# A change to a kernel

A Trainium2 kernel in raw Bass. Each change is traced through the code before it is run; then its result is given, and at the end why.

## The inputs

From the reference program:

~~~python
D_MODEL = 1024
BATCH = 1
SEQ = 256
DEPTH = 1
HEAD_DIM = 64
RWKV_HEADS = 8
RWKV_WIDTH = RWKV_HEADS * HEAD_DIM
MOBA_HEADS = 8
MOBA_WIDTH = MOBA_HEADS * HEAD_DIM
DECAY_LORA = 64
AAA_LORA = 64
GATE_LORA = 160
MOBA_BLOCK = 256
MOBA_TOPK = 3
Q_CHUNK = 64
ROT_DIM = HEAD_DIM // 4
ROPE_THETA = 500000.0
D_FF = 2816
CONV_WIDTH = 3
NORM_EPS = 1e-6
GN_EPS = 64e-5
N_BRANCH = 2
RWKV_IN = 3 * RWKV_WIDTH + DECAY_LORA + AAA_LORA + GATE_LORA
MOBA_IN = 3 * MOBA_WIDTH
GATE_IN = N_BRANCH * D_MODEL
IN_COLS = RWKV_IN + MOBA_IN + GATE_IN
DEPTH_2 = 2
CHUNK = 64
Q_BLOCK = 128
N_MIXERS = 2
N_HEADS = 16
D_ATT = N_HEADS * HEAD_DIM
SSM_GROUP = 16
D_SSM = D_MODEL
N_GROUPS = D_SSM // SSM_GROUP
STATE = 64
_FF_RAW = -(-8 * D_MODEL // 3)
D_FF_2 = -(-_FF_RAW // 256) * 256
N_FOX = (DEPTH_2 + 1) // 2
N_S5 = DEPTH_2 // 2
EPS = 1e-6
DT_MIN = 1e-3
DT_MAX = 1e-1
_drawn_inputs = setup_inputs
def setup_inputs(seed=0):
    out = dict(first_inputs(seed))
    for name, value in second_inputs(seed + 1).items():
        if name != "x":
            out[name + "_2"] = value
    return out
def setup_inputs(seed=0):
    import zlib
    import numpy as np
    out = dict(_drawn_inputs(seed))
    spreads = {}
    factors = {'w_decay_up': 5.408,
     'rwkv_ln_g': 5.681,
     'rwkv_ln_b': 4.033,
     'q_norm_g': 8.0,
     'k_norm_g': 8.0,
     'ffn_conv_b': 3.472,
     'fox_q_gain_2': 4.602,
     'fox_k_gain_2': 4.59,
     's5_lam_re_2': 8.0,
     's5_c_re_2': 2.684,
     's5_c_im_2': 2.681,
     'mix_post_gain_2': 2.981,
     'ffn_pre_gain_2': 2.71,
     'ffn_post_gain_2': 3.9}
    for name, (base, spread) in spreads.items():
        noise = np.random.default_rng([zlib.crc32(name.encode()), seed]).standard_normal(out[name].shape)
        drawn = base * np.exp(spread * noise) if base else spread * noise
        out[name] = jnp.asarray(drawn.astype(out[name].dtype))
    for name, factor in factors.items():
        out[name] = (out[name] * factor).astype(out[name].dtype)
    return out
~~~

## The kernel

This version passes the check below. Parts that the changes do not touch are left out, as marked.

~~~python
from contextlib import ExitStack
import numpy as np
import concourse.bass as bass
from concourse import mybir
ALU = mybir.AluOpType
ACT = mybir.ActivationFunctionType
F32 = mybir.dt.float32
F32R = mybir.dt.float32r
BF16 = mybir.dt.bfloat16
I32 = mybir.dt.int32
AX = mybir.AxisListType.X
P = 128
S = 256
# ... lines 14 to 113 left out
def order_of_work():
# ... lines 115 to 145 left out
    def stream(name, nk, acts, after=None, banks=None):
# ... lines 147 to 150 left out
        def use(n, kp, j, sub, done):
# ... lines 152 to 154 left out
            emit("product", name, n, k, j, banks[j].name, acts.name, acts.k0, first, last, done,
                 both_sides(acts.tok[k])[j], banks[j].free if first else ())
# ... lines 157 to 220 left out
    def to_acts(src, ready, acts, nk, gain=None, k0=0, extra=(), kbs=None):
        for kb in kbs or range(nk // 2):
            b, p, k = bank(), new(), k0 + 2 * kb
            emit("to_acts", p, src, kb, acts.name, acts.k0 + k, gain and (gain[0], gain[1] + k), b.name, b.free,
                 [kb_of(ready[j], kb) for j in range(2)], extra)
            acts.tok[k] = acts.tok[k + 1] = ("lo_of", p, 1)
            if gain is not None:
                acts.tok[k] = ("lo_of", p, 0)
# ... lines 229 to 247 left out
    def flat(ready):
        return tuple(e for part in ready for e in part) if isinstance(ready, list) else (ready,)
# ... lines 250 to 260 left out
    def take(dst, name, j, c0, w, func, b, extra=()):
        assert norm["tok"] is not None
        emit("take", dst, name, j, c0, w, func, b.name, norm["tok"], extra)
# ... lines 264 to 292 left out
    def heads_T(src, dst, nt_, ready, gain=None, extra=(), kbs=None):
# ... lines 294 to 299 left out
        return tuple(toks)
# ... lines 301 to 352 left out
    def take_z(name, dst, w, mu0):
        tiles = [(i, min(P, w - i * P)) for i in range((w + P - 1) // P)]
        done = ()
        for kb in range(0, len(tiles), 2):
# ... lines 357 to 360 left out
            zb_free[ib] = tuple(("z", name, kb, sub) for sub in range(n))
# ... lines 362 to 461 left out
    attention("m", 8, qk_t, tuple(("take", "mv", j) for j in range(2)), fill)
# ... lines 463 to 545 left out
    def residual(stage, names, nk, acts, first, between=None):
# ... lines 547 to 549 left out
        banks = whole(stream(names[0], nk, acts))
# ... lines 551 to 554 left out
        whole(stream(names[1], nk, acts, {(0, TAIL - 1): lambda b_: add(1, 0, b_), (1, 1): lambda b_: first(),
# ... lines 556 to 562 left out
    def conv_tiles(i, n, a_dst, a_name, ca, b_dst, b_name, cb):
        held = {}
        def across(u):
            held[u] = (bank(), bank())
            for part, b, dst, name, c0 in ((0, held[u][0], a_dst, a_name, ca), (1, held[u][1], b_dst, b_name, cb)):
                b.held = True
                emit("conv_T", i, u, part, dst, name, c0, b.name, b.free)
# ... lines 570 to 608 left out
    x2_all = tuple(e for j in range(2) for c in range(2) for e in x2[j][c])
# ... lines 610 to 613 left out
    def postnorm(names, nk, acts, then=None, begun=None, beside_tail=lambda banks: None):
# ... lines 615 to 633 left out
        banks = whole(begun or stream(names[0], nk, acts))
# ... lines 635 to 638 left out
        banks = whole(stream(names[1], nk, acts, {(0, 0): beside_tail, (0, 1): biases, (0, TAIL - 1): half_way, (1, 2): lambda b_: first()}))
        take_in(1, 1, banks)
        close(1)
        gain_free[0] = tuple(("post_times", i, c, j) for c in range(2) for j in range(2))
        norm["h"] = tuple(("post", i, c, j) for c in range(2) for j in range(2))
# ... lines 644 to 671 left out
    def forget_gates():
# ... lines 673 to 678 left out
        emit("forget_mm", b.name, b.free, tuple(e for k in range(8) for e in both_sides(main.tok[k])))
# ... lines 680 to 765 left out
    fox_ready = tuple(qk_t) + (("forget_q",), ("forget_part", 2), ("chead",))
    attention("f", 16, fox_ready, tuple(("take", f"fv{c}", j) for c in range(2) for j in range(2)), step4, q_o)
# ... lines 768 to 772 left out
    x3_all = tuple(e for j in range(2) for c in range(2) for e in x3[j][c])
# ... lines 774 to 848 left out
    def drive(m_):
        bs = [bank() for _ in range(4)]
        emit("drive", m_, [b.name for b in bs], [b.free for b in bs], tuple(u_t[m_]))
# ... lines 852 to 859 left out
    def near(m_, banks):
# ... lines 861 to 889 left out
    emit("s5_scan", 0)
    near(0, si_banks)
    u_t[1].extend(heads_T("h", "uT", 8, us_ready, kbs=[2, 3]))
    emit("s5_add", 2)
    emit("s5_scan", 1)
    drive(1)
    emit("s5_add", 3)
    emit("s5_states", 0)
    emit("s5_scan", 2)
    emit("s5_states", 1)
    emit("s5_scan", 3)
    emit("s5_states", 2)
    emit("s5_states", 3)
    turn(4)
    emit("s5_add", 4)
    emit("s5_far", 0, [b.name for b in y_banks[0]])
    near(1, banks)
    turn(5)
    emit("s5_add", 5)
    turn(6)
    turn(7)
    split_next()
    parts(0)
    parts(1)
    emit("s5_scan", 4)
    emit("s5_add", 6)
    emit("s5_scan", 5)
    emit("s5_add", 7)
    emit("s5_states", 4)
    split_next()
    emit("s5_scan", 6)
    emit("s5_states", 5)
    sg = [stream("sg0", 8, main, banks=si_banks)]
    next(sg[0])
    next(sg[0])
    emit("s5_scan", 7)
    emit("s5_states", 6)
    b2 = [bank() for _ in range(2)]
    for b in b2:
        b.held = True
    sg.append(stream("sg1", 8, main, banks=b2))
    next(sg[1])
    emit("s5_states", 7)
    next(sg[1])
    emit("s5_far", 1, [b.name for b in y_banks[1]])
    parts(2)
    parts(3)
    def sigmoids(c, banks):
        for j in range(2):
            emit("glu_gate", c, j, banks[j].name)
            banks[j].free = (("glu_gate", c, j),)
            banks[j].held = False
    def gated(kb):
        b = bank()
        emit("glu", kb, b.name, b.free)
        b.free = (("glu_y", kb),)
        main.tok[2 * kb] = main.tok[2 * kb + 1] = ("glu_lo", kb)
    sigmoids(0, whole(sg[0]))
    next(sg[1])
    gated(0)
    gated(1)
    sigmoids(1, whole(sg[1]))
    soon.append(lambda: (gated(2), gated(3)))
    x5, second = postnorm(["so0", "so1"], 8, main, ("ffn_pre", 8))
    x6, _ = swiglu(1, second)
    for c in range(2):
        for j in range(2):
            emit("store", c, j, x6[j][c])
    return order
class Tiles:
    pass
def place(nc, ctx):
    t = Tiles()
    def sb(name, shape, dt=F32, stack=ctx):
        return stack.enter_context(nc.sbuf_tensor(name, shape, dt))
    t.st = sb("st", [P, 64])
    t.vec = sb("vec", [P, NVEC])
    with ExitStack() as s0:
        t.raw = [sb(f"raw{i}", [P, 1024], F32, s0) for i in range(NR)]
    t.wlo = [sb(f"wlo{i}", [P, 1024], F32R) for i in range(NR)]
# ... lines 970 to 976 stand in the diff
    t.eps = sb("eps", [P, 4])
    t.nt = sb("nt", [P, 4, 64])
    sb("to_a_multiple_of_512", [P, 16])
    t.bank = {}
    for kind in "wt":
        for i in range(4):
            t.bank[kind, i] = ctx.enter_context(nc.psum_tensor(f"{kind}ps{i}", [P, 512], F32))
    t.acts = {"a": (a_hi, a_lo)}
    with ExitStack() as s1:
        arena = sb("arena", [P, 101 * 256], F32, s1)
        def view(kb, n):
            at0 = int(round(kb * 256))
            return arena[:, at0:at0 + n]
        def halves(kb, n=1024):
            return view(kb, n).rearrange("p (j c) -> p j c", j=2)
        def quarters(kb, n=1024):
            return view(kb, n).rearrange("p (t s) -> p t s", t=4)
        t.yb, t.gates = halves(0), halves(4, 4096)
        t.mq, t.mk, t.mqT, t.mkT, t.mv = halves(4), halves(8), quarters(12), quarters(16), halves(20)
        t.mprob = [view(24, 384), view(25.5, 384)] + [sb(f"mprob{i}", [P, 384], F32, s1)[:, :] for i in (2, 3)]
        t.mprobT = [view(42, 384), sb("mprobT1", [P, 384], F32, s1)[:, :]]
        t.sq = view(30, 512)
        t.rt = view(32, 512).rearrange("p (a n) -> p a n", a=4)
        t.qkg = sb("qkg", [P, 4, 64], F32, s1)
        t.posi = sb("posi", [P, 2], I32, s1)
        t.rope = sb("rope", [P, 6, 2, 8], F32, s1)
        t.mrs = sb("mrs", [P, 32], F32, s1)
        t.mss = t.st[:, 8:40].rearrange("p (i j h) -> p i j h", i=2, j=2)
        t.mrr = t.mrs[:, :].rearrange("p (i j h) -> p i j h", i=2, j=2)
        t.zr, t.zk, t.zv = (quarters(52 + 4 * i) for i in range(3))
        t.lor = view(64, 768).rearrange("p (t s) -> p t s", t=3)
        t.zt = halves(67)
        t.zb = [view(kb, 514).rearrange("p (k s) -> p k s", k=2) for kb in (71, 73.25)]
        t.AR = t.h[:, :, :].rearrange("p j c -> p (j c)").rearrange("p (t c a s) -> p t c a s", t=4, c=2, a=2)
        t.btl, t.ktl = (view(kb, 1024).rearrange("p (t c s) -> p t c s", t=4, c=2) for kb in (28, 32))
        t.Vt = view(36, 1024).rearrange("p (c n) -> p c n", c=2)
        t.Bt, t.Kt = view(40, 512), view(42, 512)
        t.bon, t.gg = quarters(44), quarters(48)
        t.cs = view(76, 1032).rearrange("p (n s) -> p n s", n=8)
        t.Wp = view(80.25, 1032).rearrange("p (n s) -> p n s", n=8)
        t.Wn = view(84.5, 1024).rearrange("p (n s) -> p n s", n=8)
        t.av, t.kk, t.tm = quarters(88.5), quarters(92.5), quarters(96.5)
        t.wlora = view(36, 1024)
        t.wda, t.wgu = t.wlora[:, 0:512], t.wlora[:, 512:1024]
        t.wg2 = view(40, 512)[0:32, :]
        t.r8 = sb("r8", [8, S], F32, s1)
        t.fac = sb("fac", [P, 2, 4], F32, s1)
        t.mmx, t.mnb = sb("mmx", [P, 4, 2], F32, s1), sb("mnb", [P, 4, 2], F32, s1)
        t.msum = sb("msum", [P, 2, 8], F32, s1)
        t.wp1 = t.Wp[:, :, 1:P + 1].rearrange("p (t c) s -> p t c s", t=4)
        t.wp0 = t.Wp[:, :, 0:P].rearrange("p (t c) s -> p t c s", t=4)
        t.wn = t.Wn[:, :, :].rearrange("p (t c) s -> p t c s", t=4)
        t.Sm = view(52, 4096).rearrange("p (h a s) -> p h a s", h=8, a=4)
        t.TT = view(72, 1024).rearrange("p (h s) -> p h s", h=8)
        t.M1 = view(76, 512).rearrange("p (h s) -> p h s", h=8)
        t.Ao = [[view(kb, 512).rearrange("p (h s) -> p h s", h=4) for kb in pair] for pair in ((80, 82), (68, 70))]
        t.RU, t.U = view(84, 512), view(86, 512)
        t.S0 = view(88, 256).rearrange("p (t v) -> p t v", t=4)
# ... lines 1035 to 1041 stand in the diff
        t.aT = [sb(f"aT{i}", [P, 2, S], F32, s3) for i in range(2)]
        t.cv = [sb(f"cv{i}", [P, 2, S], F32, s3) for i in range(2)]
    t.gain = sb("gain0", [P, D])
    t.sqj = sb("sqj", [P, 512])
    with ExitStack() as s4:
        t.fq, t.fk, t.fv, t.fgt = (sb(name, [P, 2, D], F32, s4) for name in ("fq", "fk", "fv", "fgt"))
        t.wf = sb("wf", [P, 8, 16], F32, s4)
        t.wfh, t.wfl = sb("wfh", [P, 8, 8, 16], F32R, s4), sb("wfl", [P, 8, 8, 16], F32R, s4)
        t.fprob = [sb(f"fprob{i}", [P, 384], F32, s4)[:, :] for i in range(4)]
        t.fprobT = [sb(f"fprobT{i}", [P, 384], F32, s4)[:, :] for i in range(2)]
        t.fc = sb("fc", [16, 4, S], F32, s4)
        t.cqt = sb("cqt", [P, 2, 16], F32, s4)
        t.frs = sb("frs", [P, 2, 16], F32, s4)
        t.fmx, t.fnb = sb("fmx", [P, 4, 2], F32, s4), sb("fnb", [P, 4, 2], F32, s4)
        t.fgq = sb("fgq", [P, 1], F32, s4)
        t.cparts = sb("cparts", [P, S], BF16, s4)
        t.chead = sb("chead", [P, 16], BF16, s4)
        t.cone = sb("cone", [P, 16], F32, s4)
        t.fss, t.frr = sb("fss", [P, 64], F32, s4), sb("frr", [P, 64], F32, s4)
        t.fs4 = t.fss[:, :].rearrange("p (i j h) -> p i j h", i=2, j=2)
        t.fr4 = t.frr[:, :].rearrange("p (i j h) -> p i j h", i=2, j=2)
        t.fqT, t.fkT = sb("fqT", [P, 8, S], F32, s4), sb("fkT", [P, 8, S], F32, s4)
    with ExitStack() as s6:
        rot = sb("rot", [P, 4096], F32, s6)
        t.ct, t.stb = (rot[:, 2048 * i:2048 * i + 2048].rearrange("p (i j) -> p i j", i=32) for i in range(2))
        t.tmp512 = [rot[:, 512 * i:512 * i + 512] for i in range(4)]
        t.tmp1024 = [rot[:, 1024 * i:1024 * i + 1024].rearrange("p (k g) -> p k g", k=8) for i in range(4)]
        t.pr = sb("pr", [P, 16, 32], F32, s6)
        t.bt = [sb(f"bt{i}", [P, 8, 2, P], F32, s6) for i in range(4)]
        rdc = sb("rdc", [P, 1024], F32, s6)
        t.rd = [rdc[:, 512 * i:512 * i + 512] for i in range(2)]
        old = CON_AT["bones"]
        t.cc = [sb("cc0", [P, 32, 2, 16], F32, s6)] + [a.rearrange("p (i r c) -> p i r c", i=32, r=2) for a in (t.con[:, old:old + 1024], rdc[:, :])]
        t.bT = [a.rearrange("p (k r c) -> p k r c", k=2, r=2) for a in (t.con[:, old + 1024:old + 1536], t.sqj[:, :])]
        t.eye4 = t.con[:, old + 1536:old + 1568]
        t.skip = t.con[:, old + 1568:old + 1824].rearrange("p (k c) -> p k c", k=8)
# ... lines 1078 to 1086 stand in the diff
    t.sg = [t.h[:, :, 512 * i:512 * (i + 1)] for i in range(2)]
    t.src = {"x": t.x, "h": t.h, "yb": t.yb, "fq": t.fq, "fk": t.fk, "sg0": t.sg[0], "sg1": t.sg[1], "mq": t.mq, "mk": t.mk}
    t.dst = {"mq": t.mq, "mk": t.mk, "mv": t.mv, "zt": t.zt, "gates": t.gates, "at0": t.at[0], "at1": t.at[1], "sg0": t.sg[0], "sg1": t.sg[1],
             "fq": t.fq, "fk": t.fk, "fv": t.fv, "fgt": t.fgt, "h": t.h}
    t.turned = {"mqT": t.mqT, "mkT": t.mkT, "fqT": t.fqT, "fkT": t.fkT, "uT": t.uT}
    t.z = {"lor": t.lor, "zk": t.zk, "zr": t.zr, "zv": t.zv}
    return t
def vcol(t, name, i=0, rows=P):
    return t.vec[0:rows, VEC_AT[name] + i:VEC_AT[name] + i + 1]
def vcols(t, name, n):
    return t.vec[:, VEC_AT[name]:VEC_AT[name] + n]
def const(t, name, n):
    return t.con[:, CON_AT[name]:CON_AT[name] + n]
def heads(ap, n):
    return ap.rearrange("p (h d) -> p h d", h=n)
def wide(ap, n):
    return ap.unsqueeze(2).to_broadcast([ap.shape[0], ap.shape[1], n])
def by2(ap):
    return ap.rearrange("p (k s) -> p k s", k=2)
def by4(ap):
    return ap.rearrange("p (h s) -> p h s", h=4)
def over4(ap):
    return ap.unsqueeze(1).to_broadcast([P, 4, P])
def s5_unit(t, n):
    m_, q = n // 4, n % 4
    flat = t.bt[q][:, :, :, :].rearrange("p k r g -> p (k r g)")[:, 1024 * m_:1024 * m_ + 1024]
    a, b = (flat[:, 512 * i:512 * i + 512].rearrange("p (k r j) -> p k r j", k=4, r=2) for i in range(2))
    tt = slice(16 * m_ + q, 16 * m_ + q + 13, 4)
    cosines, sines = (x[:, tt, :].unsqueeze(2).to_broadcast([P, 4, 2, 64]) for x in (t.ct, t.stb))
    return a, b, flat, cosines, sines, tt
def sync_program(eng, nc, t, s, m, A, out, order):
    sp = Waiter(eng)
    do = {}
    def part(f):
        do[f.__name__] = f
        return f
    def wait_all(events):
        for e in events:
            sp.wait_ge(*m.at(*e))
    def fetch(dst, src, sem, *event):
        nc.sync.dma_start(dst, src).then_inc(m.done(sem, *event, by=16), 16)
    @part
    def ident_load():
        fetch(t.con[:, 0:P], A["ident"], s.ident, "ident")
    @part
    def vec_load():
        fetch(t.vec[:, :], A["vec"], s.con, "con")
    @part
    def x_load(c):
        cols = slice(c * 512, (c + 1) * 512)
        for j in range(2):
            fetch(t.x[:, j, cols], A["x"][j * P:(j + 1) * P, cols], s.x[c, j], "x_in", c, j)
    @part
    def tables():
        fetch(t.con[:, P:NCON], A["con"], s.tab, "con_rest")
        fetch(t.maskw[:, :], A["mask"], s.tab, "tab")
    @part
    def load(n):
        name, kp, w = SLABS[n]
        if n >= NR:
            sp.wait_ge(*m.at("slab", n - NR))
        fetch(t.raw[n % NR][:, 0:2 * w], A["w_" + name][kp], s.raw[n % NR], "raw", n)
    @part
    def moba_loads():
        fetch(t.qkg[:, :, :], A["qkg"], s.att, "gains")
        fetch(t.posi[:, :], A["posi"], s.att, "moba_in")
    @part
    def lora_loads():
        fetch(t.wlora, A["wlora"], s.lora, "wlora")
        fetch(t.wg2, A["wg2"], s.lora, "lora")
    @part
    def load_gain(i, free):
        wait_all(free)
        fetch(t.gain[:, :], A["post"][i:i + 1, :].to_broadcast([P, D]), s.gain, "post_gain", i)
    @part
    def fox_start(x2):
        wait_all(x2)
        fetch(t.wf[:, :, :], A["wf"], s.wf, "wf")
    @part
    def s5_loads(x3):
# ... lines 1167 to 1178 left out
def scalar_program(eng, nc, t, s, m, A, order):
# ... lines 1180 to 1200 left out
    def to_acts(p, src, kb, acts, k, gain, b, freed, ready, extra):
        hi = t.acts[acts][0]
# ... lines 1203 to 1212 left out
    def turn_side(p, j, kb, gname, g0, b, freed, ready):
        hi = t.acts["a"][0]
# ... lines 1215 to 1224 left out
    def take(dst, name, j, c0, w, func, b, r, extra):
# ... lines 1226 to 1229 left out
        activate(t.dst[dst][:, j, c0:c0 + w], t.bank[b][:, 0:w], f, scale=t.st[:, 2 + j:3 + j]).then_inc(m.done(s.act_out, "take", name, j), 1)
# ... lines 1231 to 1363 left out
    def y_scale(kb, b, freed):
        act.wait_ge(*m.at("y", kb))
        act.wait_ge(*m.at("grp", "g3", 1))
        activate(t.acts["a"][0][:, 4 + 2 * kb:6 + 2 * kb, :], t.Y[:, 2 * kb:2 * kb + 2, :], ACT.Copy).then_inc(m.done(s.act_out, "y_hi", kb), 1)
# ... lines 1368 to 1377 left out
    def conv_hi(i, u):
        k = 4 * i + 2 * u
        act.wait_ge(*m.at("conv_gate", i, u))
        activate(t.acts["f0"][0][:, k:k + 2, :], t.cv[u][:, :, :], ACT.Copy).then_inc(m.done(s.act_out, "conv_hi", i, u), 1)
# ... lines 1382 to 1459 left out
    def c_spread(k):
        act.wait_ge(*m.at("c_power", k))
        act.wait_ge(*m.at("slab", SLABS.index(("0dn1", 5, 512))))
        for g in range(2):
            rows, cols = slice(64 * g, 64 * g + 64), slice(16 * g, 16 * g + 16)
            for m_ in range(2):
                activate(t.cp[m_][rows, :, :, k, cols], t.cc[k][rows, 16 * m_:16 * m_ + 16, :, :], ACT.Copy).then_inc(
# ... lines 1467 to 1474 left out
    def k_table(m_, b):
        act.wait_ge(*m.at("k_skip", m_))
        activate(t.near[m_][:, :, 1:3, :], by4(t.bank[b][:, :])[:, :, 32:96].rearrange("p k (d c) -> p k d c", d=2), ACT.Copy).then_inc(
# ... lines 1478 to 1487 left out
    def s5_parts(kb, b):
# ... lines 1489 to 1493 left out
        activate(t.acts["a"][0][:, 2 * kb:2 * kb + 2, :], y2, ACT.Copy).then_inc(m.done(s.act_out, "s5_hi", kb), 1)
# ... lines 1495 to 1499 left out
    def glu(kb, b, freed):
        act.wait_ge(*m.at("glu_y", kb))
        activate(t.acts["a"][0][:, 2 * kb:2 * kb + 2, :], t.uT[:, 2 * kb:2 * kb + 2, :], ACT.Copy).then_inc(m.done(s.act_out, "glu_hi", kb), 1)
# ... lines 1503 to 1505 left out
def vector_program(eng, nc, t, s, m, order):
# ... lines 1507 to 1542 left out
    def to_acts(p, src, kb, acts, k, gain, b, freed, ready, extra):
        hi, lo = t.acts[acts]
# ... lines 1545 to 1554 left out
    def turn_side(p, j, kb, gname, g0, b, freed, ready):
        hi, lo = t.acts["a"]
# ... lines 1557 to 1729 left out
    def pair_scores(c, i, banks, freed):
# ... lines 1731 to 1737 left out
        for u in range(2):
            d = t.Sm[:, 2 * i + u].rearrange("p (w a) s -> p w (a s)", w=2)
            dve.wait_ge(*m.at("pair", c, i, u))
# ... lines 1741 to 1809 left out
    def y_low(kb):
        hi, lo = t.acts["a"]
# ... lines 1812 to 1849 left out
    def conv_lo(i, u):
        hi, lo = t.acts["f0"]
# ... lines 1852 to 1887 left out
    def gate_up(dst, name, up, j, c0, w, b):
# ... lines 1889 to 1891 left out
        V.scalar_tensor_tensor(d, t.bank[b][:, c0:c0 + w], t.st[:, 2 + j:3 + j], d, ALU.mult, ALU.mult).then_inc(
# ... lines 1893 to 2040 left out
    def c_power3():
# ... lines 2042 to 2052 left out
        for g in range(2):
            rows, cols = slice(64 * g, 64 * g + 64), slice(16 * g, 16 * g + 16)
            V.tensor_tensor(t.cp3[rows, :, 0, cols], re[rows], by_im[rows], ALU.add).then_inc(m.done(s.dve_out, "c3_re", g), 1)
            V.tensor_tensor(t.cp3[rows, :, 1, cols], im[rows], by_re[rows], ALU.subtract).then_inc(
# ... lines 2057 to 2076 left out
    def k_table(m_, b):
        dve.wait_ge(*m.at("k_build", 2 * m_ + 1))
        dve.wait_ge(*m.at("skip_weights"))
        V.tensor_tensor(t.near[m_][:, :, 0, :], by4(t.bank[b][:, :])[:, :, 0:32], t.skip[:, 4 * m_:4 * m_ + 4, :], ALU.add).then_inc(
# ... lines 2081 to 2107 left out
    def s5_parts(kb, b):
        hi, lo = t.acts["a"]
# ... lines 2110 to 2113 left out
    def glu(kb, b, freed):
        hi, lo = t.acts["a"]
# ... lines 2116 to 2124 left out
def gpsimd_program(eng, nc, t, s, m, order):
# ... lines 2126 to 2230 left out
    def c_zero():
        pool.wait_ge(*m.at("slab", SLABS.index(("0dn1", 5, 512))))
        for m_ in range(2):
            for g in range(2):
                rows, cols = slice(64 * g, 64 * g + 64), slice(16 - 16 * g, 32 - 16 * g)
                pool.wait_ge(*m.last(s.pool_out))
                G.memset(t.cp[m_][rows, :, :, :, cols].rearrange("p i r k c -> p (i r k) c"), 0.0).then_inc(m.done(s.pool_out, "c_zero", m_, g), 1)
        pool.wait_ge(*m.at("c_zero", 1, 1))
    @part
    def c_power3():
        pool.wait_ge(*m.at("grp", "0dn1", 1))
        for g in range(2):
            rows, cols = slice(64 * g, 64 * g + 64), slice(16 - 16 * g, 32 - 16 * g)
            pool.wait_ge(*m.last(s.pool_out))
            G.memset(t.cp3[rows, :, :, cols], 0.0).then_inc(m.done(s.pool_out, "c3_zero", g), 1)
# ... lines 2246 to 2285 left out
def tensor_program(eng, nc, t, s, m, order):
# ... lines 2287 to 2298 left out
    def product(name, n, k, j, b, acts, k0, first, last, done, ready, freed):
        w, sub = SLABS[n][2], k % 2
        wh, wl = (a[:, sub * w:(sub + 1) * w] for a in (t.whi[n % NH], t.wlo[n % NR]))
        xh, xl = (a[:, k0 + k, j * P:(j + 1) * P] for a in t.acts[acts])
# ... lines 2303 to 2324 left out
    def to_acts(p, src, kb, acts, k, gain, b, freed, ready, extra):
# ... lines 2326 to 2454 left out
    def pair_scores(c, i, banks, freed):
        pe.wait_ge(*m.at("ar", 3))
        pe.wait_ge(*m.at("ktl", 3))
        for n_, keys in enumerate((t.btl, t.ktl)):
            for u in range(2):
# ... lines 2460 to 2463 left out
                if n_:
                    mm.then_inc(m.done(s.pe_side, "pair", c, i, u), 1)
# ... lines 2466 to 2596 left out
    def conv_T(i, u, which, dst, name, c0, b, freed):
        wait_all(freed)
        for sub in range(2):
            for j in range(2):
                k = c0 + (2 * u + sub) * P
# ... lines 2602 to 2605 left out
    def forget_mm(b, freed, ready):
# ... lines 2607 to 2609 left out
        o, (ah, al) = t.bank[b][:, 0:S], t.acts["a"]
# ... lines 2611 to 2650 left out
    def k_build(p, b, freed):
# ... lines 2652 to 2655 left out
        for k in range(2):
            kt = 2 * p + k
            for r in range(2):
                for q in range(4):
                    mm = T.matmul(t.bank[b][32 * q:32 * q + 32, P * (kt % 4):P * (kt % 4) + 96], t.bT[p % 2][:, k, r, 32 * q:32 * q + 32],
                                  t.cp[kt // 4][:, 4 * (kt % 4) + q, r, :, :], start=(r == 0), stop=(r == 1), tile_position=(0, 32 * q))
# ... lines 2662 to 2677 left out
    def y_part(banks, kt, c0, n):
        at0 = 256 * (kt % 2) + c0
        return t.bank[banks[kt % 4 // 2]], slice(at0, at0 + n)
    @part
    def s5_near(m_, banks, freed):
# ... lines 2683 to 2685 left out
        for kt in range(4 * m_, 4 * m_ + 4):
            for lag in range(4):
                w, c0, u0, n = (t.near[m_][:, kt % 4, lag, :], 64 * lag, 0, 192 - 64 * lag) if lag < 3 else (t.skip[:, kt, :], 192, 192, 64)
                b, cols = y_part(banks, kt, c0, n)
# ... lines 2690 to 2693 left out
    def s5_far(m_, banks):
# ... lines 2695 to 2698 left out
        for kt in range(4 * m_, 4 * m_ + 4):
            for step in range(4):
                n = 64 if step == 3 else 63
                b, cols = y_part(banks, kt, 64 * step + 64 - n, n)
                for r in range(2):
                    for q in range(4):
                        c = t.cp3[:, 4 * kt + q, r, :] if step == 2 else t.cp[m_][:, 4 * (kt % 4) + q, r, (1, 2, 0, 0)[step], :]
# ... lines 2706 to 2723 left out
        self.act_hi, self.act_out = make("act_hi"), make("act_out")
# ... lines 2725 to 2785 left out
def arrays_of(inputs):
    I = {k: np.asarray(v) for k, v in inputs.items()}
# ... lines 2788 to 2806 left out
    out["qkg"] = np.stack([rows(I["q_norm_g"]), rows(I["k_norm_g"]), rows(I["q_norm_g"]), rows(I["k_norm_g"])], 1)
# ... lines 2808 to 2813 left out
    out["post"] = np.stack([mp[0], fp[0], mp[1], fp[1]])
# ... lines 2815 to 2873 left out
~~~

## The check

Each version is built for the chip and then run in the instruction-level simulator with its race detector on. The run must end, and the outputs must be finite and agree with the reference within bounds. A version can fail by a data race, a semaphore race, a deadlock, NaN or inf, wrong values, a read of memory that it has not written, or a refusal by the build. The simulator fills memory that was never written with NaN and refuses most reads of bytes that still belong to an earlier tile.

## Change 1, to the kernel above

~~~diff
--- before.py
+++ after.py
@@ -970,7 +970,8 @@
     t.whi = [sb(f"whi{i}", [P, 1024], F32R) for i in range(NH)]
     t.x = sb("x", [P, 2, D])
     t.h = sb("h", [P, 2, D])
-    a_hi, a_lo = sb("a_hi", [P, 8, S], F32R), sb("a_lo", [P, 8, S], F32R)
+    pair = sb("a_pair", [P, 8, S, 2], F32R)
+    a_hi, a_lo = (pair[:, :, :, i] for i in range(2))
     t.con = sb("con", [P, NCON])
     t.maskw = sb("maskw", [P, 3 * P], mybir.dt.int16)
     t.maskb = t.maskw[:, :].bitcast(BF16).rearrange("p (a s) -> p a s", a=3)
@@ -1035,7 +1036,8 @@
         t.Y, t.Y2 = quarters(89), quarters(93)
         t.ua = [view(52 + 2 * i, 512) for i in range(4)]
     def hidden(name, stack):
-        t.acts[name] = (sb(name + "_hi", [P, 22, S], F32R, stack), sb(name + "_lo", [P, 22, S], F32R, stack))
+        pair = sb(name + "_pair", [P, 22, S, 2], F32R, stack)
+        t.acts[name] = tuple(pair[:, :, :, i] for i in range(2))
     with ExitStack() as s3:
         hidden("f0", s3)
         t.at = [sb(f"at{i}", [P, 2, 512], F32, s3) for i in range(2)]
@@ -1078,9 +1080,9 @@
         with ExitStack() as s5:
             hidden("f1", s5)
         over = sb("over", [P, 11264], F32, s6)
-        t.cp = [over[:, c0:c0 + 3072].rearrange("p (i r k c) -> p i r k c", i=16, r=2, k=3) for c0 in (0, 5632)]
-        t.cp3 = over[:, 3072:5120].rearrange("p (i r c) -> p i r c", i=32, r=2)
-        t.near = [over[:, c0:c0 + 384].rearrange("p (k d c) -> p k d c", k=4, d=3) for c0 in (5120, 10752)]
+        t.cp = [over[:, c0:c0 + 3072].rearrange("p (i r k c) -> p i r k c", i=16, r=2, k=3) for c0 in (0, 3072)]
+        t.cp3 = over[:, 6144:8192].rearrange("p (i r c) -> p i r c", i=32, r=2)
+        t.near = [over[:, c0:c0 + 384].rearrange("p (k d c) -> p k d c", k=4, d=3) for c0 in (8192, 10752)]
         t.uT = over[:, 8704:10752].rearrange("p (k s) -> p k s", k=8)
     with ExitStack() as s5:
         hidden("f2", s5)
~~~

### Trace

1. The hunks.
   - Hunk 1: `a_hi` and `a_lo` become the two interleaved halves of `a_pair` [P, 8, S, 2].
   - Hunk 2: `hidden` does the same for f0, f1 and f2 with [P, 22, S, 2].
   - Hunk 3: inside `over`, `cp[1]` moves from 5632 to 3072, `cp3` from 3072 to 6144, and `near[0]` from 5120 to 8192. `uT` and `near[1]` stay.
   - No wait, increment, PSUM bank or loop changes.

2. Space. `a_pair` is 8·256·2·4 = 16384 B per partition, against 2·8192 before. A hidden pair is 45056 B, against 2·22528. Every later address is therefore unchanged.

3. Do the pieces of `over` collide? The word ranges are `cp[0]` 0–3072, `cp[1]` 3072–6144, `cp3` 6144–8192 (32·2·32 = 2048), `near[0]` 8192–8576, `uT` 8704–10752 and `near[1]` 10752–11136. All are disjoint and end below 11264.

4. `hidden("f1", s5)` is released before `over` is allocated, and both have 11264 words, so they share bytes. In the old layout, hi k sat at 256k and lo k at 5632+256k. In the new one, both halves of k sit in 512k to 512k+511. The new coverage is:
   - `cp[0]`: k 0–5
   - `cp[1]`: k 6–11
   - `cp3`: k 12–15
   - `near[0]`: k 16
   - `uT`: k 17–20
   - `near[1]`: k 21

5. Can `c_zero` or `c_spread` overwrite f1 while the `0dn1` products still read it? Both wait on `m.at("slab", SLABS.index(("0dn1", 5, 512)))`. A slab carries two k (`sub = k % 2`), so kp 5 holds k 10 and 11. `load` reuses raw slots after the same kind of event, and `wlo` lies in raw's bytes, so the event has to stand for finished products. Slabs 6–10 still read k 12–21, words 6144 upward. `cp[1]` ends exactly at 6144. The old pieces covered hi 0–11 and lo 0–11; the new ones cover that same set. Leaving only one half's layout changed would have broken this, but both moved together.

6. `cp3` lies over k 12–15, which slabs 6 and 7 read. Pool's `c_power3` waits `m.at("grp", "0dn1", 1)` before its memsets, which is the end of the group. Vector's wait is in left-out lines; its old target was hi 12–19, needed until slab 9, which is later than the new need.

7. `near[0]` moves from hi k 20–21 to k 16. The Vector part waits `k_build` 2m+1, a PE instruction. The Trainium skill's TensorE page says matmuls complete in program order, so a point that was late enough for k 20–21 is late enough for k 16. `near[1]` now also covers hi 21, and `uT` covers both halves of k 17–20. `uT` is produced from `h` after the FFN result, downstream of every `0dn1` product. For `near[1]`, m=1 follows m=0's builds, which already had to be past hi 20–21.

8. f0 over the arena: hi k 0 used to land in the first 22 KiB and lo in the next 22. ACT and Vector now both touch all 44 KiB. The old tenants there (`yb`, gates, mq, Vt, btl and others) feed the residual that the convolution's input comes from, so each writer is downstream of them. f2 lies over `rot`, `pr` and most of `bt`; these feed scans, states and `s5_far`, and the swiglu input follows from those.

9. Do interleaved halves create a new hazard in `a`? ACT writes hi of a k pair and Vector writes lo of the same pair at other words. Different k stay in separate 512-word blocks. For `glu_hi`, ACT waits `glu_y`, which follows PE work issued after the products on those k.

10. Operand legality. `pair[:, :, :, i]` is an AP [P, k, S] with steps 512 and 2. `activate(t.acts["a"][0][:, 2 * kb:2 * kb + 2, :], ...)` is partition plus two free dims. In `product`, `xh` becomes 128 columns at step 2 (8 bytes), partition still from dim 0, start element-aligned. `forget_mm` takes `ah` and `al` through the same kind of slice. The skill's contiguity penalties concern speed; it names no unit-step rule for a float32r SBUF operand. Whether the builder has one cannot be told from the printed lines.

11. Who writes the new views first? Each half goes through `t.acts` by the same names on both sides, so values match element for element. `cp` and `cp3` keep shapes, and the complementary column memsets still fill them.

12. Weighing: no fault is found. The riskiest access is the early write of `cp[1]` at words 3072–6144 beside the running tail of `0dn1`; the slab-5 wait closes it, since k 0–11 ends at 6144. The remaining doubt is the stride-2 float32r operand at build. The forecast is a pass.

Verdict before the run: it passes the check (chance of passing: 84 in 100).

### Result

The version passed the check. It also gave the right result on a Trainium2 chip.

## Why change 1 passed

A near version failed with a data race:

~~~text
RaceCondition: Single-core race (core 0)
WRITE(over) without proper synchronization with prior op READ(f1_pair) which is PE instruction #4101, but this WRITE is only synchronized with PE instructions through #4098.
Prior Instruction I-9841 :  PE Matmult out=[dt.float32@wps0_set:[[512, 128], [1, 512]]] in=[dt.float32r@wlo3_set:[[1024, 128], [1, 512]], dt.float32r@f1_pair_set+6144:[[11264, 128], [2, 128]]] start_tensor_calc=False stop_tensor_calc=False tile_size=(128, 128) tile_position=(0, 0) 
[cut]
~~~

From that version to this one:

~~~diff
--- before.py
+++ after.py
@@ -1081,7 +1081,7 @@
             hidden("f1", s5)
         over = sb("over", [P, 11264], F32, s6)
-        t.cp = [over[:, c0:c0 + 3072].rearrange("p (i r k c) -> p i r k c", i=16, r=2, k=3) for c0 in (0, 5632)]
-        t.cp3 = over[:, 3072:5120].rearrange("p (i r c) -> p i r c", i=32, r=2)
-        t.near = [over[:, c0:c0 + 384].rearrange("p (k d c) -> p k d c", k=4, d=3) for c0 in (5120, 10752)]
+        t.cp = [over[:, c0:c0 + 3072].rearrange("p (i r k c) -> p i r k c", i=16, r=2, k=3) for c0 in (0, 3072)]
+        t.cp3 = over[:, 6144:8192].rearrange("p (i r c) -> p i r c", i=32, r=2)
+        t.near = [over[:, c0:c0 + 384].rearrange("p (k d c) -> p k d c", k=4, d=3) for c0 in (8192, 10752)]
         t.uT = over[:, 8704:10752].rearrange("p (k s) -> p k s", k=8)
     with ExitStack() as s5:
~~~

The place most likely to break is the early fill of `cp[1]` while the tail of `0dn1` still multiplies from f1, whose bytes `over` reuses.

After hunk 2, both halves of k occupy words 512k to 512k+511. `c_zero` and `c_spread` wait on `m.at("slab", SLABS.index(("0dn1", 5, 512)))`, which covers k 0–11, words 0–6143. Hunk 3 puts `cp` at `(0, 3072)`, so the pair ends exactly at 6144. `cp3`, at 6144–8191 (k 12–15), is zeroed by Pool only after `m.at("grp", "0dn1", 1)`.

The near version had the interleaved `f1_pair` but still `c0 in (0, 5632)`. Its `cp[1]` spanned 5632–8703, reaching k 11–16. The message's read is `f1_pair_set+6144` with step 2, which is k 12, hi, j 0, used by slab 6. The write was ordered only through #4098, while that matmul is #4101. The writer is not named, but of the pieces of `over` in that version only `cp[1]` holds word 6144, and the printed parts that fill `cp[1]` are `c_zero` and `c_spread`.

The old offset was sound in the kernel before the change because words 5632–8703 were then lo 0–11, which slab 5 also covers. The deciding rule comes from code and message: where another engine is the last reader of those words, a buffer over released bytes may be written only after a wait covering that last reader.

The trace in hindsight. The forecast was right, and step 5 decided it: `cp[1]` "ends exactly at 6144" against a wait that covers k 0–11. Its remark that "only one half's layout changed would have broken this" fits the near version only if "half" means one of the two tensors: there the hi and lo of `f1` had both moved and the pieces of `over` had not. The result settles step 10's doubt: the step-2 float32r operand builds and runs, and the message prints it as `[2, 128]`. Steps 5 to 8 lean partly on left-out lines: where "slab" is recorded, Vector's wait in `c_power3`, the order of `k_build`, and the tenants under f0. The simulator found no race there, and the chip gave the right result.

To carry over. When a tensor's layout is interleaved and another tensor later reuses its bytes, recompute which rows each reused piece covers and check that each early write's wait covers the last reader of those rows.
